# A change to a kernel

A Trainium2 kernel in raw Bass. Each change is traced through the code before it is run; then its result is given, and at the end why.

## The inputs

From the reference program:

~~~python
D_MODEL = 1024
BATCH = 1
SEQ = 256
DEPTH = 2
CHUNK = 64
Q_BLOCK = 128
N_A_LAYERS = DEPTH // 2
N_B_LAYERS = DEPTH - N_A_LAYERS
CONV_WIDTH = 31
D_FF = 4 * D_MODEL
N_HEADS = 8
QK_NOPE_DIM = 128
QK_ROPE_DIM = 64
QK_HEAD_DIM = QK_NOPE_DIM + QK_ROPE_DIM
V_HEAD_DIM = 128
Q_LORA_RANK = 384
KV_LORA_RANK = 256
ROPE_BASE = 10000.0
RMS_EPS = 1e-6
LN_EPS = 1e-5
HEAD_DIM = 64
ROPE_DIM = HEAD_DIM // 4
ROPE_THETA = 500000.0
N_FOX_HEADS = 8
N_DSA_HEADS = 8
N_MOBA_HEADS = D_MODEL // HEAD_DIM
DSA_KV_RANK = 128
DSA_NOPE_DIM = HEAD_DIM - ROPE_DIM
DSA_V_DIM = HEAD_DIM
N_IDX_HEADS = 4
IDX_DIM = 64
DSA_TOPK_MAX = 256
MOBA_BLOCK = 256
MOBA_TOPB_MAX = 3
D_FF_2 = 2816
CONV_WIDTH_2 = 3
MOBA_Q_CHUNK = 16
EPS = 1e-6
N_EVEN = (DEPTH + 1) // 2
N_ODD = DEPTH // 2
FOX_WIDTH = N_FOX_HEADS * HEAD_DIM
DSA_WIDTH = N_DSA_HEADS * HEAD_DIM
EVEN_IN_DIM = sum(EVEN_SIZES)
ODD_IN_DIM = 3 * N_MOBA_HEADS * HEAD_DIM
_drawn_inputs = setup_inputs
def setup_inputs(seed=0):
    out = dict(first_inputs(seed))
    for name, value in second_inputs(seed + 1).items():
        if name != "x":
            out[name + "_2"] = value
    return out
def setup_inputs(seed=0):
    import zlib
    import numpy as np
    out = dict(_drawn_inputs(seed))
    spreads = {}
    factors = {'conv_b_pw1': 2.865,
     'conv_ln_b': 2.749,
     'mla_q_norm_g': 3.315,
     'attn_norm_2': 8.0,
     'ffn_norm_2': 8.0,
     'final_norm_2': 2.91,
     'b_fox_f_2': 5.232,
     'g_ckv_2': 8.0,
     'w_uk_2': 2.951,
     'conv_b_2': 8.0}
    for name, (base, spread) in spreads.items():
        noise = np.random.default_rng([zlib.crc32(name.encode()), seed]).standard_normal(out[name].shape)
        drawn = base * np.exp(spread * noise) if base else spread * noise
        out[name] = __import__('jax').numpy.asarray(drawn.astype(out[name].dtype))
    for name, factor in factors.items():
        out[name] = (out[name] * factor).astype(out[name].dtype)
    return out
~~~

## The kernel

This version passes the check below. Parts that the changes do not touch are left out, as marked.

~~~python
from contextlib import ExitStack
import numpy as np
import concourse.bass as bass
from concourse import mybir
P = 128
D = 1024
T = 256
DC = D // P
TT = T // P
D_FF = 4096
FC = D_FF // P
# ... lines 12 to 17 stand in the diff
Q_RANK, KV_RANK = 384, 256
MOBA_HEADS = 16
HD = 64
ROPE2 = 16
IDX_HEADS = 4
TOPK = T // 4
CHUNK = 64
UNIT = 4096
HALF = UNIT // 2
SW = 256.0
SX = 4.0
SF = 1.0
INV = 1.0 / (SW * SX)
INVF = 1.0 / (SW * SF)
RMS_EPS = 1e-6
LN_EPS = 1e-5
MASKED = -1e30
TAKEN = -3e38
RING = 4
# ... lines 37 to 39 left out
SPAN = P + T
F32 = mybir.dt.float32
F16 = mybir.dt.float16
# ... lines 43 to 45 left out
STREAM = [("pw1", 4), ("pw2", 2), ("ff1_0", 8), ("ff2_0", 8), ("kv", 1), ("dq", 1), ("ukv", 1), ("uq", 2),
          ("wo", 2), ("ff1_1", 8), ("ff2_1", 8), ("even", 6), ("oute", 2), ("up_0", 11), ("down_0", 8),
          ("odd", 6), ("outo", 2), ("up_1", 11), ("down_1", 8)]
FIRST = {}
UNITS = 0
for _name, _n in STREAM:
    FIRST[_name] = UNITS
    UNITS += _n
HALVES = 2 * UNITS
USED = {2 * FIRST["kv"] + 1: 3 * D - HALF, 2 * FIRST["dq"] + 1: 3 * D - HALF, 2 * FIRST["uq"]: 5 * Q_RANK,
        2 * FIRST["uq"] + 1: 5 * Q_RANK, 2 * FIRST["uq"] + 2: 2 * Q_RANK, 2 * FIRST["uq"] + 3: 1,
        2 * FIRST["even"] + 2: D + DC * (HEADS + IDX_HEADS), 2 * FIRST["even"] + 3: 1}
QUARTER = HALF // 4
SPREAD = {"mla": (1, 2 * FIRST["uq"] + 5, 2), "even": (0, 2 * FIRST["even"] + 12, 4), "moba": (0, 2 * FIRST["odd"] + 13, 3)}
def spread(kind, step, last):
    first, g, halves = SPREAD[kind]
    n = step - first
# ... lines 63 to 70 stand in the diff
VCOLS = 0
# ... lines 72 to 78 stand in the diff
for _name, _n in CONSTANTS:
    CCOL[_name] = CCOLS
    CCOLS += _n
NORMS = [("mix_pre_0", DC), ("mix_post_0", DC), ("ffn_pre_0", DC), ("ffn_post_0", DC), ("mix_pre_1", DC),
         ("kv_norm", KV_RANK // P), ("q_norm", Q_RANK // P), ("mix_post_1", DC), ("ffn_pre_1", DC),
         ("ffn_post_1", DC), ("attn_0", DC), ("g_ckv", 1), ("ffn2_0", DC), ("attn_1", DC), ("ffn2_1", DC),
         ("final", DC)]
NORM_AT = {}
NORM_CHUNKS = dict(NORMS)
for _i, (_name, _n) in enumerate(NORMS):
    NORM_AT[_name] = _i
def _starts(names):
    at, found = 0, {}
    for name in names:
        found[name] = at
        at += NORM_CHUNKS.get(name, DC)
    return found
LATE = ("ffn_pre_0", "mix_pre_1", "ffn_pre_1", "attn_0", "ffn2_0", "attn_1", "ffn2_1")
LATE_ADDED = ("ffn2_0", "attn_1", "ffn2_1")
POSTS = ("mix_post_0", "ffn_post_0", "mix_post_1", "ffn_post_1")
SCALE_AT = _starts(["mix_pre_0", "kv_norm", "q_norm", "g_ckv"])
# ... lines 100 to 111 stand in the diff
    c = np.zeros((P, CCOLS), np.float32)
    def put(name, value):
# ... lines 114 to 119 stand in the diff
        m = np.where(allowed, 0.0, MASKED)
        return np.concatenate([m[:P, :P], m[P:, :]], axis=1)
    put("mla_mask", spans(k // CHUNK <= q // CHUNK))
    put("causal", spans(k <= q))
    d = np.arange(P)
# ... lines 125 to 134 left out
    ang = np.arange(T, dtype=np.float32)[None, :] * inv[d % half][:, None]
    put("cos", np.cos(ang))
    put("sin", np.sin(ang) * np.where(d % ROPE < half, -1.0, 1.0)[:, None])
    put("upto", np.concatenate([(np.arange(P)[:, None] + t * P <= k) for t in range(TT)], axis=1))
    pick = np.zeros((P, HEADS))
    pick[0:HEADS] = pick[32:32 + HEADS] = np.eye(HEADS) * HD ** 0.5
# ... lines 141 to 147 stand in the diff
    return c
def conformer_mla_fox_dsa_moba_kernel(nc, w_stream, vec_dram, const_dram, x_dram, pos_dram, out_dram):
    with ExitStack() as ctx:
        def sb(name, shape, dt=F32):
            return ctx.enter_context(nc.sbuf_tensor(name, shape, dt))
        def sem(name):
            return ctx.enter_context(nc.semaphore(name))
        staged = sb("staged", [P, 2, UNIT])
        w_hi = sb("w_hi", [P, 2, UNIT], F16)
        w_lo = sb("w_lo", [P, 2, UNIT], F16)
        vec = sb("vec", [P, VCOLS])
# ... lines 159 to 163 left out
        x_hi = sb("x_hi", [P, DC, T], F16)
        x_lo = sb("x_lo", [P, DC, T], F16)
        f_hi = sb("f_hi", [P, FC, T], F16)
        f_lo = sb("f_lo", [P, FC, T], F16)
        qT = sb("qT", [P, 12, T])
        kT = sb("kT", [P, 9, T])
        val = f_lo[:, FC // 2:, :].rearrange("p c t -> p (c t)").bitcast(F32).rearrange("p (t d) -> p t d", t=TT)
        stat = sb("stat", [P, 5, T])
        tmp = sb("tmp", [P, 4, T])
# ... lines 173 to 177 left out
        probs = sb("probs", [P, 3, SPAN])
        probsT = sb("probsT", [P, 2, SPAN])
        peak = sb("peak", [P, 2, 8])
        idx = sb("idx", [P, 2, SPAN])
# ... lines 182 to 187 left out
        decay_q = xn
        decay_k = sb("decay_k", [P, T])
        ckvt = sb("ckvt", [P, TT, P])
# ... lines 191 to 205 stand in the diff
            return vec[:, VCOL[name] + i:VCOL[name] + i + n]
        def k(name, n=None):
            n = n or dict(CONSTANTS)[name]
            return cst[:, CCOL[name]:CCOL[name] + n]
# ... lines 210 to 212 left out
        landed = [sem("landed_0"), sem("landed_1")]
        hi_split = sem("hi_split")
        lo_split = sem("lo_split")
        squared = sem("squared")
# ... lines 217 to 234 stand in the diff
        normed_rows = sem("normed_rows")
        x_hi_ready = sem("x_hi_ready")
        x_lo_ready = sem("x_lo_ready")
        act_step = sem("act_step")
        dve_step = sem("dve_step")
        h_ready = {n: sem(f"h_ready_{n}") for n in ("mix_0", "ffn_0", "mix_1", "ffn_1", "oute", "down_0",
                                                   "outo", "down_1")}
        product = {n: sem(f"{n}_product") for n, _ in STREAM}
        drained = {n: sem(f"{n}_drained") for n, _ in STREAM if n not in h_ready}
# ... lines 244 to 248 left out
        stored = sem("stored")
        glu = sem("glu")
        conv_ready = sem("conv_ready")
# ... lines 252 to 258 stand in the diff
        f_lo_ready = [sem(f"f_lo_ready_{i}") for i in range(2)]
        g_first = [sem(f"g_first_{i}") for i in range(2)]
        g_normed = [sem(f"g_normed_{i}") for i in range(2)]
# ... lines 262 to 310 left out
        KINDS = {
            "mla": dict(heads=HEADS, latent=HEADS, terms=mla_terms, mask=lambda hd: k("mla_mask"), pair=False,
                        scale=float(NOPE + ROPE) ** -0.5, v=lambda hd, t: val[:, t, P * hd:P * hd + P]),
# ... lines 314 to 316 left out
            "moba": dict(heads=MOBA_HEADS, latent=MOBA_HEADS, terms=moba_terms, mask=lambda hd: k("causal"), pair=True,
                         scale=HD ** -0.5, v=lambda hd, t: val[:, t, HD * hd:HD * hd + HD]),
# ... lines 319 to 344 left out
        def _(sp):
            sp.dma_start(h[:], x_dram).then_inc(x_loaded, 16)
            early = CCOL["mla_mask"]
            sp.dma_start(cst[:, 0:early], const_dram[:, 0:early]).then_inc(loaded, 16)
            sp.dma_start(vec[:], vec_dram).then_inc(loaded, 16)
            def load(u, s):
                sp.dma_start(staged[:, s:s + 1, :], w_stream[bass.ds(u, 1)].rearrange("u p n -> p u n")).then_inc(
                    landed[s], 16)
            for e in range(2):
                half = slice(HALF * e, HALF * e + HALF)
                sp.dma_start(staged[:, 0, half], w_stream[0, :, half]).then_inc((landed_early, landed[0])[e], 16)
            load(1, 1)
            sp.dma_start(cst[:, early:], const_dram[:, early:]).then_inc(late_loaded, 16)
            sp.dma_start(posi[:], pos_dram).then_inc(late_loaded, 16)
            def stream(first, end, columns):
                def unit(i, u):
                    sp.wait_ge(lo_split, i * 4 + (2 * u - 2))
                    sp.dma_start(staged[:, u % 2:u % 2 + 1, 0:columns],
                                 w_stream[bass.ds(i * 2 + u, 1), :, 0:columns].rearrange("u p n -> p u n")).then_inc(
                        landed[u % 2], 16)
                with sp.Fori(0, (end - first) // 2) as i:
                    unit(i, first)
# ... lines 367 to 373 stand in the diff
                at = down + dict(STREAM)[f"down_{layer}"]
                stream(down, at, D_FF2)
            for c in range(DC):
                sp.wait_ge(out_written, c + 1)
                sp.dma_start(out_dram[:, c, :], xn[:, c, :]).then_inc(stored, 16)
            sp.wait_ge(stored, 16 * DC)
        @block.tensor
        def _(pe):
            def weights(s, o, n):
                return w_hi[:, s, o:o + n], w_lo[:, s, o:o + n]
            def features(out, s, o, kc, xh, xl, fresh=None):
                for c in range(kc):
                    if fresh:
                        fresh(c)
                    wh, wl = weights(s, o + P * c, P)
                    pe.matmul(out, wh, xh[:, c, :], start=(c == 0), stop=False)
                    pe.matmul(out, wh, xl[:, c, :], start=False, stop=False)
                    last = pe.matmul(out, wl, xh[:, c, :], start=False, stop=(c == kc - 1))
                return last
            def part(name, s, first, end, kc, xh, xl, c):
# ... lines 394 to 418 left out
            def arrived(g):
                pe.wait_ge(lo_split, g + 1)
# ... lines 421 to 467 left out
            def linear(name, per_unit, xh, xl, fresh=None, done=0):
                u0 = FIRST[name]
                n = 0
                for u in range(u0, u0 + dict(STREAM)[name]):
                    for j in range(per_unit):
                        if n >= done:
                            if j in (0, (per_unit + 1) // 2) or n == done:
                                arrived(2 * u + (j >= (per_unit + 1) // 2))
                            features(ps[:, bank(name, n), 0:T], u % 2, j * DC * P, DC, xh, xl,
                                     fresh if n == 0 else None).then_inc(product[name], 1)
                        n += 1
# ... lines 479 to 485 left out
            def attention(kind, start=0, stop=None, behind=None):
# ... lines 487 to 490 left out
                for i in range(start, length(kind) + BEHIND_LAG[kind] if behind else stop or length(kind)):
# ... lines 492 to 514 left out
                    if 0 <= hd < H:
# ... lines 516 to 531 left out
                        pe.matmul(o[:, P:T], spec["v"](hd, 1), pT[:, T:SPAN], start=False, stop=True).then_inc(s["out"], 1)
                    hd = i - OUT_LAG - UP_LAG
                    if latent <= hd < H:
# ... lines 535 to 539 left out
                        pe.matmul(ps[r:r + 64, c % 2, 0:T], v("w_uv2", HD * (hd - latent), HD), tmp[:, hd % 2, :], start=True,
                                  stop=True).then_inc(o_up, 1)
            pe.wait_ge(dve_step, 2)
            keep_warm(7)
            pe.wait_ge(loaded, 32)
# ... lines 545 to 578 stand in the diff
            last.then_inc(ln_summed, 1)
            keep_warm(9)
            together("pw2", 3, x_hi, x_lo, normed("layer_norm"))
            linear("pw2", 4, x_hi, x_lo, done=3)
            sums("mix_post_0")
            keep_warm(9)
            def mlp(layer):
                one, two = f"ff1_{layer}", f"ff2_{layer}"
                u0 = FIRST[one]
                def hidden_chunk(i, n):
                    s, j = n // 4, n % 4
                    if j % 2 == 0:
                        pe.wait_ge(lo_split, i * 4 + (2 * (u0 + s) + j // 2 + 1))
                    wait_from(pe, drained[one], i * 8 + (n + 1 - RING))
                    features(ps[:, n % RING, 0:T], (u0 + s) % 2, j * DC * P, DC, x_hi, x_lo).then_inc(product[one], 1)
# ... lines 594 to 600 left out
                pe.wait_ge(drained[one], FC - RING + 2)
# ... lines 602 to 766 left out
            def glu_mlp(layer):
                up, down = f"up_{layer}", f"down_{layer}"
                u0, units = FIRST[up], dict(STREAM)[up]
                def unit(i, s):
                    for j in range(2):
# ... lines 772 to 774 left out
                        first = isinstance(i, int) and i == 0 and n == 0
# ... lines 776 to 832 left out
        def _(act):
# ... lines 834 to 843 left out
            def quarter(g, q):
                o = HALF * (g % 2) + QUARTER * q
                act.wait_ge(landed[g // 2 % 2], 16 * (g // 4 + 1))
                ins = act.activation(w_hi[:, g // 2 % 2, o:o + QUARTER], staged[:, g // 2 % 2, o:o + QUARTER], ACT.Copy,
                                     scale=SW)
# ... lines 849 to 854 left out
            def root(name):
                late = name in LATE
                act.wait_ge(summed, NORM_AT[name] + 1)
                act.activation(stat[:, 0, :], STAT, ACT.Sqrt, bias=k("input_eps" if late else "rms_eps"),
                               scale=(INV ** -2 if late else 1.0) / (P * NORM_CHUNKS[name])).then_inc(rooted, 1)
            def begin(name, dst, ready, i, c, ahead=0):
                act.wait_ge(ready, i * 2 + (c + 1 + ahead))
                at = bass.ds(i * 2 + c, 1)
                act.activation(dst[:, at, :], h[:, at, :], ACT.Copy,
                               scale=vec[:, bass.ds(i * 2 + (VCOL["kv_in" if name == "mix_pre_1" else name] + c), 1)]
# ... lines 865 to 890 left out
            def attention(kind, start=0, stop=None):
                spec, s = KINDS[kind], A[kind]
                H, latent = spec["heads"], spec["latent"]
                for i in range(start, stop or length(kind)):
# ... lines 895 to 905 left out
                    if 0 <= hd < H:
# ... lines 907 to 909 left out
                        act.activation(probsT[:, hd % 2, :], ps[:, (6, 2)[hd % 2], 0:SPAN], ACT.Copy).then_inc(
                            s["probsT"], 1)
                    hd = i - OUT_LAG - 1
                    if latent <= hd < H:
# ... lines 914 to 916 left out
                        act.activation(tmp[:, hd % 2, :], ps[:, (7, 3)[hd % 2], 0:T], ACT.Copy).then_inc(o_lat, 1)
                    for c, b, hd in ended(kind, i):
# ... lines 919 to 922 left out
                        act.activation(x_hi[:, c, :], ps[:, b, 0:T], ACT.Copy, scale=SX).then_inc(s["o_hi"], 1)
# ... lines 924 to 928 left out
            for g in range(2):
                split(g)
            his("mix_pre_0", x_hi)
# ... lines 932 to 983 stand in the diff
            act.wait_ge(ln_summed, 2)
            act.activation(stat[:, 2, :], STAT, ACT.Sqrt, bias=k("ln_eps"), scale=1.0 / D).then_inc(ln_rooted, 1)
            for c in range(DC + 1):
                if c < DC:
                    act.wait_ge(ln_scaled, c + 1)
                    act.activation(xn[:, c, :], xn[:, c, :], ACT.Silu, bias=v("ln_b", c), scale=v("ln_g", c)).then_inc(
                        act_step, 1)
                if c:
                    act.wait_ge(act_step, c)
                    act.activation(x_hi[:, c - 1, :], xn[:, c - 1, :], ACT.Copy, scale=SX).then_inc(x_hi_ready, 1)
# ... lines 994 to 996 left out
            def mlp(layer):
# ... lines 998 to 1002 left out
                def hidden_chunk(i, n):
                    r = tmp[:, n % 2:n % 2 + 1, :]
                    if n % 2 == 1:
                        act.wait_ge(product[one], i * 8 + (n + 1))
# ... lines 1007 to 1011 left out
                    act.activation(f_hi[:, bass.ds(i * 8 + n, 1), :], r, ACT.Square, scale=SF ** 0.5).then_inc(
# ... lines 1013 to 1018 left out
                if layer == 0:
                    act.wait_ge(tables, 1)
                    act.activation(tmp[:, 2, :], tmp[:, 0, :], ACT.Sin).then_inc(sines, 1)
                    act.activation(tmp[:, 3, :], tmp[:, 0, :], ACT.Sin, scale=0.5).then_inc(sines, 1)
                u0, units = FIRST[two], dict(STREAM)[two]
                def unit(i, s):
                    act.wait_ge(product[two], i * 2 + (s + 1))
# ... lines 1026 to 1030 left out
                    unit(i, 1)
                unit(units // 2 - 1, 0)
                root(f"ffn_post_{layer}")
            def last_halves(name, e):
# ... lines 1035 to 1041 stand in the diff
                begin("mix_pre_1", f_hi, h_ready["ffn_0"], 0, c)
            last_halves("ff2_0", 1)
            root("mix_pre_1")
            u0 = FIRST["kv"]
            act.wait_ge(product["kv"], 2)
            split(2 * u0 + 4)
            squares("kv_norm", kT, lambda c: act.wait_ge(drained["kv"], c + 1))
            act.wait_ge(product["kv"], 3)
            split(2 * u0 + 5)
            u0 = FIRST["dq"]
            def square_latent(n):
                act.wait_ge(drained["dq"], n + 1)
                act.activation(sq[:, n, :], qT[:, n, :], ACT.Square).then_inc(squared, 1)
# ... lines 1055 to 1059 left out
            act.wait_ge(product["dq"], 3)
# ... lines 1061 to 1094 left out
            def weighted(i):
# ... lines 1096 to 1098 left out
                act.activation(scores[:, i % 2, :], ps[:, 4 + i % 2, 0:SPAN], ACT.Relu,
                               scale=float(HD) ** -0.5 * float(IDX_HEADS) ** -0.5).then_inc(dots_relu, 1)
# ... lines 1101 to 1142 left out
            def glu_mlp(layer, last_stage):
# ... lines 1144 to 1149 left out
                def pair(i, n, parts=(True, True)):
# ... lines 1151 to 1156 left out
                    if old:
                        act.wait_ge(u_drained[layer], i * 4 + n)
                        act.activation(f_hi[:, bass.ds(i * 4 + (n - 1), 1), :], tmp[:, 3 - j:4 - j, :], ACT.Copy,
                                       scale=SF).then_inc(p_hi_ready[layer], 1)
# ... lines 1161 to 1163 left out
                    if new:
                        act.wait_ge(drained[up], i * 4 + (n + 1))
                        wait_from(act, u_drained[layer], i * 4 + (n - 1))
                        act.activation(tmp[:, j, :], pad[:, j, 0:T], ACT.Identity,
                                       bias=vec[:, bass.ds(i * 4 + (VCOL[f"b_cv_{layer}"] + n), 1)],
                                       scale=vec[:, bass.ds(i * 4 + (VCOL[f"taps2_{layer}"] + n), 1)]).then_inc(
# ... lines 1170 to 1213 left out
            behind("outo", "ffn2_1")
            glu_mlp(1, True)
            root("final")
# ... lines 1217 to 1234 stand in the diff
                    pool.wait_ge(squared, at + c + 1)
                    if c > 1:
                        pool.wait_ge(pool_added, base + c - 1)
                    pool.tensor_tensor(stat[:, 4, :], sq[:, 0, :] if c == 1 else stat[:, 4, :], sq[:, c, :],
                                       ALU.add).then_inc(pool_added, 1)
            def scale_gates(layer):
                pool.wait_ge(inverted, NORM_AT[f"ffn2_{layer}"] + 1)
                with pool.Fori(0, GC // 2) as i:
                    for j in range(2):
                        pool.wait_ge(g_silu[layer], i * 2 + (j + 1))
                        pool.tensor_tensor(tmp[:, j, :], tmp[:, j, :], LATE_SCALE, ALU.mult).then_inc(g_normed[layer], 1)
# ... lines 1246 to 1254 left out
            def add_to_h(name, ready):
                for c in range(DC):
                    pool.wait_ge(m_scaled, DC * POSTS.index(name) + c + 1)
# ... lines 1258 to 1281 left out
        def _(dve):
            steps = [0]
            def step(ins):
                steps[0] += 1
                ins.then_inc(dve_step, 1)
                return steps[0]
            def chain(ins):
                dve.wait_ge(dve_step, step(ins))
# ... lines 1290 to 1312 left out
            def scale(name, src, gain, dst):
# ... lines 1314 to 1345 left out
                        dve.tensor_scalar(m[:, n, :], ps[:, n % RING, 0:T], INV, v("b_pw2", n), ALU.mult,
                                          ALU.add).then_inc(drained[name], 1)
# ... lines 1348 to 1376 left out
            def quarter(g, q):
# ... lines 1378 to 1380 left out
                ins = dve.scalar_tensor_tensor(w_lo[at], staged[at], SW, w_hi[at], ALU.mult, ALU.subtract)
# ... lines 1382 to 1412 left out
            def angles():
# ... lines 1414 to 1426 left out
                dve.tensor_scalar(tmp[:, 0, :], sq[:, 1, :], 3.1415925, -3.1415925, ALU.min, ALU.max).then_inc(tables, 1)
                dve.wait_ge(sines, 2)
                step(dve.tensor_scalar(sin2[:], tmp[:, 2, :], k("sign2"), None, ALU.mult))
                chain(dve.tensor_tensor(cos2[:], tmp[:, 3, :], tmp[:, 3, :], ALU.mult))
                chain(dve.tensor_scalar(cos2[:], cos2[:], -2.0, 1.0, ALU.mult, ALU.add))
            dve.memset(pad[:], 0.0)
# ... lines 1433 to 1502 stand in the diff
                    dve.tensor_tensor(conv[:, c, :], conv[:, c, :], stat[:, 1, :], ALU.mult).then_inc(ln_scaled, 1)
                if c >= 3:
# ... lines 1505 to 1511 stand in the diff
                u0 = FIRST[one]
                split(2 * u0 + 2)
                invert(f"ffn_pre_{layer}")
                dve.wait_ge(inverted, NORM_AT[f"ffn_pre_{layer}"] + 1)
                def hidden_low(i, n):
# ... lines 1517 to 1519 left out
                    dve.scalar_tensor_tensor(f_lo[:, at, :], f, SF, f_hi[:, at, :], ALU.mult, ALU.subtract).then_inc(
                        f_lo_ready[layer], 1)
                def hidden_chunk(i, n):
                    dve.wait_ge(product[one], i * 8 + (n + 1))
# ... lines 1524 to 1607 left out
            bias = v("b_fox", 0, HEADS)
# ... lines 1609 to 1678 left out
            def glu_mlp(layer):
# ... lines 1680 to 1685 left out
                def pair(i, n, parts=(True, True)):
# ... lines 1687 to 1698 left out
                    if new:
                        taps = [vec[:, bass.ds(i * 4 + (VCOL[f"taps2_{layer}"] + GC * q + n), 1)] for q in range(TAPS2)]
# ... lines 1701 to 1770 left out
def stream_of(a):
    out = np.zeros((UNITS, P, UNIT), np.float32)
    def put(name, unit, at, blocks):
        for b in blocks:
            out[FIRST[name] + unit, :, at:at + b.shape[1]] = b
            at += b.shape[1]
    def fill(name, chunks, per_unit, first=0):
# ... lines 1778 to 1783 left out
    first, gate = woven(a["conv_w_pw1"][0])
# ... lines 1785 to 1824 left out
def vectors_of(a):
    out = np.zeros((P, VCOLS), np.float32)
    def put(name, value):
        x = np.asarray(value, np.float32).reshape(-1, P).T
        out[:, VCOL[name]:VCOL[name] + x.shape[1]] = x
    for layer in range(2):
        for name in ("mix_pre", "mix_post", "ffn_pre", "ffn_post"):
            put(f"{name}_{layer}", a[f"{name}_g"][layer])
        put(f"attn_{layer}", a["attn_norm_2"][layer])
# ... lines 1834 to 1845 stand in the diff
    out[:, VCOL["w_uv2"]:VCOL["w_uv2"] + HEADS * HD] = a["w_uv_2"][0].reshape(P, HEADS * HD)
    return out
def kernel(**inputs):
# ... lines 1849 to 1859 left out
    args = [nc.dram_tensor(n, x.shape, mybir.dt.from_np(x.dtype), kind="ExternalInput").ap() for n, x in arrays.items()]
    args.append(nc.dram_tensor("out", (P, DC, T), F32, kind="ExternalOutput").ap())
# ... lines 1862 to 1864 left out
~~~

## The check

Each version is built for the chip and then run in the instruction-level simulator with its race detector on. The run must end, and the outputs must be finite and agree with the reference within bounds. A version can fail by a data race, a semaphore race, a deadlock, NaN or inf, wrong values, a read of memory that it has not written, or a refusal by the build. The simulator fills memory that was never written with NaN and refuses most reads of bytes that still belong to an earlier tile.

## Change 1, to the kernel above

~~~diff
--- before.py
+++ after.py
@@ -12,6 +12,13 @@
 D_FF2 = 2816
 GC = D_FF2 // P
 TAPS = 31
+PACK = 4
+PACKS = 8
+CPART = P // PACK
+U_LEN = T + PACK * (PACKS - 1)
+U_PAD = T + 32
+U_RING = 4
+SHIFTED = 16 * PACK * PACK
 TAPS2 = 3
 HEADS = 8
 NOPE, ROPE = 128, 64
@@ -63,8 +70,8 @@
     return [(g + q // 4, q % 4) for q in range(max(n, 0), 4 * halves if last else min(n + 1, 4 * halves))]
 SCALED_GAINS = ("ffn_pre_0", "mix_pre_1", "kv_in", "ffn_pre_1", "attn_0", "ffn2_0", "attn_1", "ffn2_1")
 VECTORS = [*((_name, DC) for _name in SCALED_GAINS), ("mix_pre_0", DC), ("mix_post_0", DC), ("mix_post_1", DC),
-           ("ffn_post_0", DC), ("ffn_post_1", DC), ("b_pw1", 2 * DC), ("taps", TAPS * DC),
-           ("b_dw", DC), ("ln_g", DC), ("ln_b", DC), ("b_pw2", DC), ("q_norm", Q_RANK // P), ("kv_norm", KV_RANK // P),
+           ("ffn_post_0", DC), ("ffn_post_1", DC), ("b_dw", DC), ("b_pw1", 2 * DC), ("taps", PACKS * PACK * DC),
+           ("ln_g", DC), ("ln_b", DC), ("b_pw2", DC), ("q_norm", Q_RANK // P), ("kv_norm", KV_RANK // P),
            ("final", DC), ("g_ckv", 1), ("taps2_0", TAPS2 * GC), ("taps2_1", TAPS2 * GC), ("b_cv_0", GC),
            ("b_cv_1", GC), ("b_fox", HEADS), ("w_uk2", 4 * P), ("w_uv2", HEADS * HD)]
 VCOL = {}
@@ -72,7 +79,7 @@
 for _name, _n in VECTORS:
     VCOL[_name] = VCOLS
     VCOLS += _n
-CONSTANTS = [("ident", P), ("ones", P), ("rms_eps", 1), ("input_eps", 1), ("ln_eps", 1), ("mla_mask", SPAN),
+CONSTANTS = [("copies", CPART * PACK), ("ones", P), ("rms_eps", 1), ("input_eps", 1), ("ln_eps", 1), ("mla_mask", SPAN), ("ident", P),
              ("causal", SPAN), ("swap", P), ("swap2", P), ("cos", T), ("sin", T), ("upto", TT * T), ("pick", HEADS), ("freq2", 1), ("sign2", 1)]
 CCOL = {}
 CCOLS = 0
@@ -100,12 +107,6 @@
 SQUARE_AT = _starts(["mix_pre_0", "ffn_pre_0", "mix_pre_1", "kv_norm", "q_norm", "ffn_pre_1", "attn_0", "g_ckv", "ffn2_0",
                      "attn_1", "ffn2_1"])
 ADDED_AT = _starts(["mix_post_0", "ffn_post_0", "mix_post_1", "ffn_post_1", "final"])
-CONV_VECTOR = (0, 2, 4)
-CONV_POOL = (1, 6)
-CONV_TENSOR = (3, 5, 7)
-SHARED = {CONV_TENSOR[-1]: 9, CONV_POOL[-1]: 5}
-TENSOR_TAPS = TAPS * len(CONV_TENSOR) - SHARED[CONV_TENSOR[-1]]
-POOL_TAPS = (TAPS - 1) * len(CONV_POOL) - SHARED[CONV_POOL[-1]]
 SPLIT_AT = _starts(["mix_pre_0", "layer_norm", "ffn_pre_0", "mix_pre_1", "kv_norm", "q_norm", "ffn_pre_1", "attn_0",
                     "ffn2_0", "attn_1", "ffn2_1"])
 def constants():
@@ -114,6 +115,8 @@
         value = np.asarray(value, np.float32)
         c[:value.shape[0], CCOL[name]:CCOL[name] + value.shape[1]] = value
     put("ident", np.eye(P))
+    part = np.arange(P) % CPART
+    put("copies", np.repeat(part[:, None] == np.arange(CPART)[None, :], PACK, axis=1))
     put("ones", np.ones((P, P)))
     q, k = np.arange(T)[:, None], np.arange(T)[None, :]
     def spans(allowed):
@@ -141,7 +144,7 @@
     put("pick", pick)
     put("rms_eps", np.full((P, 1), RMS_EPS))
     put("input_eps", np.full((P, 1), RMS_EPS / INV ** 2))
-    put("ln_eps", np.full((P, 1), LN_EPS))
+    put("ln_eps", np.full((P, 1), LN_EPS / INV ** 2))
     freq = np.float32(500000.0) ** (-np.arange(0, ROPE2, 2, dtype=np.float32) / np.float32(ROPE2))
     put("freq2", np.where(turned, freq[d % half2], 0.0)[:, None])
     put("sign2", np.where(turned, np.where(d % HD < half2, -1.0, 1.0), 0.0)[:, None])
@@ -191,15 +194,18 @@
         late_col = sb("late_col", [P, TT])
         LATE_SCALE = stat[:, 2, :]
         g_in = (f_hi[:, FC - DC:FC], f_lo[:, FC - DC:FC])
-        u_pad = f_hi[:].rearrange("p c t -> p (c t)").bitcast(F32)[:, 0:DC * (TAPS - 1 + T)].rearrange(
-            "p (c t) -> p c t", c=DC)
         conv = xn
-        diags = [f_lo[:].rearrange("p c t -> p (c t)").bitcast(F32), qT[:].rearrange("p c t -> p (c t)")]
-        DIAGS = (FC * T // 2 + 12 * T) // P
-        def diagonal(n):
-            n %= DIAGS
-            first = FC * T // 2 // P
-            return diags[0][:, P * n:P * n + P] if n < first else diags[1][:, P * (n - first):P * (n - first) + P]
+        def pack_weights(b):
+            return b[:].rearrange("p c t -> p (c t)").rearrange("p (c q m r) -> p c q m r", c=DC, q=PACKS, r=PACK)
+        pack_hi, pack_lo = pack_weights(f_hi), pack_weights(f_lo)
+        glu_parts = probs[:].rearrange("p b n -> p (b n)").bitcast(F16).rearrange("p (b h t) -> p b h t", b=U_RING, h=2)
+        U_SIZE = PACK * 2 * U_LEN
+        shifted = [b[:].rearrange("p c t -> p (c t)").bitcast(F16)[:, U_SIZE * i:U_SIZE * (i + 1)].rearrange(
+            "p (r h t) -> p r h t", r=PACK, h=2) for b in (qT, kT) for i in range(2)]
+        idx16 = idx[:].rearrange("p b n -> p (b n)").bitcast(F16)
+        TAP_COLS = PACKS * PACK * DC
+        taps_hi, taps_lo, copies16 = (idx16[:, 0:TAP_COLS], idx16[:, TAP_COLS:2 * TAP_COLS],
+                                      idx16[:, 2 * TAP_COLS:2 * TAP_COLS + CPART * PACK])
         ps = ctx.enter_context(nc.psum_tensor("ps", [P, 8, 512], F32))
         STAT = ps[:, 7, 0:T]
         def v(name, i=0, n=1):
@@ -217,18 +223,17 @@
         m_squared = sem("m_squared")
         m_added = sem("m_added")
         x_loaded = sem("x_loaded")
+        tables_made = sem("tables_made")
+        pack_built = sem("pack_built")
+        u_hi_ready = sem("u_hi_ready")
+        u_lo_ready = sem("u_lo_ready")
+        u_shifted = [sem(f"u_shifted_{b}") for b in range(U_RING)]
         conv_product = sem("conv_product")
-        conv_added = sem("conv_added")
-        conv_started = sem("conv_started")
-        pool_diag = sem("pool_diag")
-        act_diag = sem("act_diag")
-        diag_used = sem("diag_used")
-        conv_drained = sem("conv_drained")
+        conv_half = sem("conv_half")
         summed = sem("summed")
         inverted = sem("inverted")
         rooted = sem("rooted")
         scaled = sem("scaled")
-        gains_scaled = sem("gains_scaled")
         pool_added = sem("pool_added")
         col_turned = sem("col_turned")
         col_ready = sem("col_ready")
@@ -252,7 +257,6 @@
         ln_summed = sem("ln_summed")
         ln_centred = sem("ln_centred")
         ln_squared = sem("ln_squared")
-        ln_inverted = sem("ln_inverted")
         ln_rooted = sem("ln_rooted")
         ln_scaled = sem("ln_scaled")
         f_hi_ready = [sem(f"f_hi_ready_{i}") for i in range(2)]
@@ -367,7 +371,21 @@
                     unit(i, first + 1)
                 if (end - first) % 2:
                     unit(0, end - 1)
-            at = 2
+            def spread_glu(c):
+                sp.wait_ge(u_lo_ready, c + 1)
+                if c >= U_RING:
+                    sp.wait_ge(conv_product, c - U_RING + 1)
+                for j in range(PACK):
+                    for r in range(PACK):
+                        sp.dma_start(shifted[c % U_RING][CPART * j:CPART * j + CPART, r, :, :],
+                                     glu_parts[CPART * r:CPART * r + CPART, c % U_RING, :, j:j + U_LEN]).then_inc(u_shifted[c % U_RING], 16)
+            for u in range(2, 8):
+                sp.wait_ge(lo_split, 2 * u - 2)
+                sp.dma_start(staged[:, u % 2, :], w_stream[u]).then_inc(landed[u % 2], 16)
+                if 3 <= u < 7:
+                    spread_glu(2 * u - 6)
+                    spread_glu(2 * u - 5)
+            at = 8
             for layer in range(2):
                 down = FIRST[f"down_{layer}"]
                 stream(at, down, UNIT)
@@ -545,34 +563,45 @@
             sums("mix_pre_0")
             keep_warm(8)
             together("pw1", 2, x_hi, x_lo, normed("mix_pre_0"))
-            linear("pw1", 4, x_hi, x_lo, done=2)
-            def mean(chunks, ends=False):
-                for n, c in enumerate(chunks):
-                    if c in CONV_VECTOR:
-                        pe.wait_ge(conv_ready, CONV_VECTOR.index(c) + 1)
-                    elif c in SHARED:
-                        pe.wait_ge(conv_ready, len(CONV_VECTOR) + 1 + list(SHARED).index(c))
-                    elif c in CONV_POOL:
-                        pe.wait_ge(conv_added, (CONV_POOL.index(c) + 1) * (TAPS - 1))
-                    else:
-                        pe.wait_ge(conv_drained, CONV_TENSOR.index(c) + 1)
-                    last = pe.matmul(STAT, k("ones"), conv[:, c, :], start=(c == 1), stop=(ends and n == len(chunks) - 1))
-                if ends:
+            def glu_chunk(j):
+                u, s = FIRST["pw1"] + j // 2, (FIRST["pw1"] + j // 2) % 2
+                for e in range(2):
+                    n = 2 * j + e
+                    if e == 0:
+                        arrived(2 * u + j % 2)
+                    if j >= 2:
+                        pe.wait_ge((drained["pw1"], glu)[e], j - 1)
+                    features(ps[:, n % RING, 0:T], s, n % 4 * DC * P, DC, x_hi, x_lo).then_inc(product["pw1"], 1)
+            def conv_chunk(c):
+                b = 4 + c % 3
+                pe.wait_ge(u_shifted[c % U_RING], SHIFTED * (c // U_RING + 1))
+                pe.wait_ge(pack_built, 2 * c + 2)
+                if c >= 3:
+                    pe.wait_ge(conv_ready, c - 2)
+                u = shifted[c % U_RING]
+                for q in range(PACKS):
+                    for r in range(PACK):
+                        o = ps[CPART * r:CPART * r + CPART, b, :].rearrange("p (h t) -> p h t", h=2)
+                        pe.matmul(o, pack_hi[:, c, q, :, r], u[:, r, :, PACK * q:PACK * q + T], start=(q == 0), stop=False)
+                    for r in range(PACK):
+                        last = pe.matmul(ps[CPART * r:CPART * r + CPART, b, 0:T], pack_lo[:, c, q, :, r],
+                                         u[:, r, 0, PACK * q:PACK * q + T], start=False, stop=(q == PACKS - 1))
+                last.then_inc(conv_product, 1)
+            def mean(c):
+                pe.wait_ge(conv_ready, c + 1)
+                last = pe.matmul(STAT, k("ones"), conv[:, c, :], start=(c == 0), stop=(c == DC - 1))
+                if c == DC - 1:
                     last.then_inc(ln_summed, 1)
-            for q, c in enumerate(CONV_TENSOR):
-                pe.wait_ge(glu, c + 1)
-                count = min(TAPS, TENSOR_TAPS - TAPS * q)
-                for tap in range(count):
-                    n = TAPS * q + tap
-                    if n < DIAGS:
-                        pe.wait_ge(pool_diag, n + 1)
-                    else:
-                        pe.wait_ge(act_diag, n - DIAGS + 1)
-                    pe.matmul(ps[:, 4 + q, 0:T], diagonal(n), u_pad[:, c, tap:tap + T], start=(tap == 0),
-                              stop=(tap == count - 1)).then_inc(diag_used, 1)
-                if q == 1:
-                    mean((1, 3, 0, 2))
-            mean((5, 4, 7, 6), True)
+            for j in range(1, DC):
+                glu_chunk(j)
+                if j >= 2:
+                    conv_chunk(j - 2)
+            conv_chunk(DC - 2)
+            for c in range(DC - 2):
+                mean(c)
+            conv_chunk(DC - 1)
+            mean(DC - 2)
+            mean(DC - 1)
             for c in range(DC):
                 pe.wait_ge(ln_squared, c + 1)
                 last = pe.matmul(STAT, k("ones"), sq[:, c, :], start=(c == 0), stop=(c == DC - 1))
@@ -932,52 +961,29 @@
             for g in range(2, 4):
                 split(g)
             act.wait_ge(loaded, 32)
-            todo = [(c, tap) for c in CONV_POOL for tap in range(TAPS - SHARED.get(c, 0))]
-            def taps(count, chunks):
-                for _ in range(count):
-                    if not todo or todo[0][0] >= chunks:
-                        return
-                    c, tap = todo.pop(0)
-                    if tap == 0:
-                        act.wait_ge(glu, c + 1)
-                        act.activation(conv[:, c, :], u_pad[:, c, 0:T], ACT.Identity, bias=v("b_dw", c),
-                                       scale=v("taps", c)).then_inc(conv_started, 1)
-                        continue
-                    n = CONV_POOL.index(c) * (TAPS - 1) + tap - 1
-                    if n >= 4:
-                        act.wait_ge(conv_added, n - 3)
-                    act.activation(tmp[:, n % 4, :], u_pad[:, c, tap:tap + T], ACT.Copy,
-                                   scale=v("taps", DC * tap + c)).then_inc(conv_product, 1)
+            def conv_second(c):
+                act.wait_ge(conv_product, c + 1)
+                act.activation(conv[:, c, :], ps[:, 4 + c % 3, T:2 * T], ACT.Identity, bias=v("b_dw", c)).then_inc(
+                    conv_half, 1)
             u0 = FIRST["pw1"]
+            act.wait_ge(tables_made, 1)
             for j in range(DC):
                 act.wait_ge(product["pw1"], 2 * j + 1)
                 if j >= 2:
                     act.wait_ge(glu, j - 1)
                 act.activation(m[:, 2 * (j % 2), :], ps[:, 2 * j % RING, 0:T], ACT.Sigmoid, bias=v("b_pw1", DC + j),
                                scale=INV).then_inc(drained["pw1"], 1)
+                act.wait_ge(glu, j + 1)
+                if j >= U_RING:
+                    act.wait_ge(u_shifted[j - U_RING], SHIFTED)
+                act.activation(glu_parts[:, j % U_RING, 0, TAPS - 1:TAPS - 1 + T], m[:, 2 * (j % 2) + 1, :], ACT.Copy,
+                               scale=INV * SX).then_inc(u_hi_ready, 1)
                 act.wait_ge(product["pw1"], 2 * j + 2)
-                act.activation(m[:, 2 * (j % 2) + 1, :], ps[:, (2 * j + 1) % RING, 0:T], ACT.Identity,
-                               bias=v("b_pw1", j), scale=INV).then_inc(drained["pw1"], 1)
                 split(2 * u0 + j + 4)
-                if j:
-                    taps(4, j)
-            made = DIAGS
-            for q, c in enumerate(CONV_TENSOR):
-                while made < min(TAPS * (q + 2) + DIAGS // 2, TENSOR_TAPS):
-                    act.wait_ge(diag_used, made - DIAGS + 1)
-                    act.activation(diagonal(made), k("ident"), ACT.Copy,
-                                   scale=v("taps", DC * (made % TAPS) + CONV_TENSOR[made // TAPS])).then_inc(act_diag, 1)
-                    made += 1
-                    if made % 2:
-                        taps(1, DC)
-                if q == len(CONV_TENSOR) - 1:
-                    taps(TAPS * len(CONV_POOL), DC)
-                    break
-                if q:
-                    taps(6, DC)
-                act.wait_ge(diag_used, TAPS * (q + 1))
-                act.activation(conv[:, c, :], ps[:, 4 + q, 0:T], ACT.Identity, bias=v("b_dw", c)).then_inc(
-                    conv_drained, 1)
+                if j >= 3:
+                    conv_second(j - 3)
+            for c in range(DC - 3, DC):
+                conv_second(c)
             for c in range(DC):
                 act.wait_ge(ln_centred, c + 1)
                 act.activation(sq[:, c, :], conv[:, c, :], ACT.Square).then_inc(ln_squared, 1)
@@ -1035,7 +1041,6 @@
                 u = FIRST[name] + dict(STREAM)[name] - 1
                 act.wait_ge(product[name], dict(STREAM)[name])
                 split(2 * u + e + 4)
-            act.wait_ge(gains_scaled, 1)
             mlp(0)
             last_halves("ff2_0", 0)
             for c in range(DC):
@@ -1217,18 +1222,13 @@
         @block.gpsimd
         def _(pool):
             pool.wait_ge(loaded, 32)
-            for n in range(DIAGS):
-                pool.tensor_scalar(diagonal(n), k("ident"), v("taps", DC * (n % TAPS) + CONV_TENSOR[n // TAPS]), None,
-                                   ALU.mult).then_inc(pool_diag, 1)
-            n = 0
-            for q, c in enumerate(CONV_POOL):
-                pool.wait_ge(conv_started, q + 1)
-                for tap in range(1, TAPS - SHARED.get(c, 0)):
-                    pool.wait_ge(conv_product, n + 1)
-                    if tap > 1:
-                        pool.wait_ge(conv_added, n)
-                    pool.tensor_tensor(conv[:, c, :], conv[:, c, :], tmp[:, n % 4, :], ALU.add).then_inc(conv_added, 1)
-                    n += 1
+            pool.wait_ge(tables_made, 4)
+            for c in range(DC):
+                for taps, packed in ((taps_hi, pack_hi), (taps_lo, pack_lo)):
+                    w = taps[:, PACKS * PACK * c:PACKS * PACK * (c + 1)].rearrange("p (q r) -> p q r", q=PACKS)
+                    pool.tensor_tensor(packed[:, c, :, :, :], w.unsqueeze(2).to_broadcast([P, PACKS, CPART, PACK]),
+                                       copies16.rearrange("p (m r) -> p m r", r=PACK).unsqueeze(1).to_broadcast(
+                                           [P, PACKS, CPART, PACK]), ALU.mult).then_inc(pack_built, 1)
             def add_squares(name):
                 base, at = (DC - 1) * LATE_ADDED.index(name), SQUARE_AT[name]
                 for c in range(1, DC):
@@ -1433,70 +1433,47 @@
             dve.memset(logf_rows[:], 0.0)
             chain(dve.memset(decay_k[:], 0.0))
             step(dve.memset(decay_k[32:DECAY, :], 1.0))
-            step(dve.memset(u_pad, 0.0))
+            step(dve.memset(probs[:], 0.0))
             dve.wait_ge(loaded, 32)
             at = slice(VCOL[SCALED_GAINS[0]], VCOL[SCALED_GAINS[-1]] + DC)
-            dve.tensor_scalar(vec[:, at], vec[:, at], SX, None, ALU.mult).then_inc(gains_scaled, 1)
+            dve.tensor_scalar(vec[:, at], vec[:, at], SX, None, ALU.mult)
+            at = slice(VCOL["b_dw"], VCOL["b_pw1"] + DC)
+            dve.tensor_scalar(vec[:, at], vec[:, at], 1.0 / INV, None, ALU.mult).then_inc(tables_made, 1)
+            dve.tensor_copy(copies16, k("copies")).then_inc(tables_made, 1)
+            dve.tensor_scalar(taps_hi, v("taps", 0, TAP_COLS), SW, None, ALU.mult).then_inc(tables_made, 1)
+            dve.wait_ge(tables_made, 3)
+            dve.scalar_tensor_tensor(taps_lo, v("taps", 0, TAP_COLS), SW, taps_hi, ALU.mult, ALU.subtract).then_inc(tables_made, 1)
             invert("mix_pre_0")
             split(0)
             scale("mix_pre_0", h, "mix_pre_0", (x_hi, x_lo))
             for g in range(1, 4):
                 split(g)
-            share = m[:, 4, :]
-            lanes, waiting, behind_tap = [], [*CONV_VECTOR, *SHARED], {}
-            def taps(count, chunks):
-                for _ in range(count):
-                    while len(lanes) < 2 and waiting and waiting[0] < chunks:
-                        c = waiting.pop(0)
-                        lanes.append([c, TAPS - SHARED[c] if c in SHARED else 0])
-                    if not lanes:
-                        return
-                    c, tap = lanes[0]
-                    at = share if c == CONV_POOL[-1] else conv[:, c, :]
-                    if c not in behind_tap:
-                        dve.wait_ge(glu, c + 1)
-                        taken = u_pad[:, c, tap:tap + T]
-                        behind_tap[c] = step(
-                            dve.tensor_scalar(at, taken, v("taps", DC * tap + c), None, ALU.mult) if at is share else
-                            dve.tensor_scalar(at, taken, v("taps", DC * tap + c), v("b_dw", c), ALU.mult, ALU.add))
-                    else:
-                        dve.wait_ge(dve_step, behind_tap[c])
-                        ins = dve.scalar_tensor_tensor(at, u_pad[:, c, tap:tap + T], v("taps", DC * tap + c), at, ALU.mult,
-                                                       ALU.add)
-                        if tap < TAPS - 1 or c not in CONV_VECTOR:
-                            behind_tap[c] = step(ins)
-                        else:
-                            ins.then_inc(conv_ready, 1)
-                    lanes[0][1] += 1
-                    if tap == TAPS - 1:
-                        lanes.pop(0)
-                    else:
-                        lanes.append(lanes.pop(0))
+            def conv_first(c):
+                dve.wait_ge(conv_half, c + 1)
+                dve.tensor_tensor(conv[:, c, :], conv[:, c, :], ps[:, 4 + c % 3, 0:T], ALU.add).then_inc(conv_ready, 1)
             u0 = FIRST["pw1"]
+            dve.wait_ge(tables_made, 1)
             for j in range(DC):
-                dve.wait_ge(drained["pw1"], 2 * j + 2)
-                dve.tensor_tensor(u_pad[:, j, TAPS - 1:TAPS - 1 + T], m[:, 2 * (j % 2), :], m[:, 2 * (j % 2) + 1, :],
-                                  ALU.mult).then_inc(glu, 1)
+                dve.wait_ge(drained["pw1"], j + 1)
+                dve.wait_ge(product["pw1"], 2 * j + 2)
+                dve.scalar_tensor_tensor(m[:, 2 * (j % 2) + 1, :], ps[:, (2 * j + 1) % RING, 0:T], v("b_pw1", j),
+                                         m[:, 2 * (j % 2), :], ALU.add, ALU.mult).then_inc(glu, 1)
+                dve.wait_ge(u_hi_ready, j + 1)
+                dve.scalar_tensor_tensor(glu_parts[:, j % U_RING, 1, TAPS - 1:TAPS - 1 + T], m[:, 2 * (j % 2) + 1, :],
+                                         INV * SX, glu_parts[:, j % U_RING, 0, TAPS - 1:TAPS - 1 + T], ALU.mult,
+                                         ALU.subtract).then_inc(u_lo_ready, 1)
                 split(2 * u0 + j + 4)
-                if j:
-                    taps(7, j)
-            taps(TAPS * DC, DC)
-            dve.wait_ge(dve_step, max(behind_tap.values()))
-            dve.wait_ge(diag_used, TENSOR_TAPS)
-            c = CONV_TENSOR[-1]
-            dve.tensor_tensor(conv[:, c, :], conv[:, c, :], ps[:, 4 + len(CONV_TENSOR) - 1, 0:T], ALU.add).then_inc(
-                conv_ready, 1)
-            dve.wait_ge(conv_added, POOL_TAPS)
-            c = CONV_POOL[-1]
-            dve.tensor_tensor(conv[:, c, :], conv[:, c, :], share, ALU.add).then_inc(conv_ready, 1)
+                if j >= 3:
+                    conv_first(j - 3)
+            for c in range(DC - 3, DC):
+                conv_first(c)
             dve.wait_ge(ln_summed, 1)
-            dve.wait_ge(conv_ready, len(CONV_VECTOR) + len(SHARED))
+            dve.wait_ge(conv_ready, DC)
             chain(dve.tensor_scalar(stat[:, 0, :], STAT, 1.0 / D, None, ALU.mult))
             for c in range(DC):
                 dve.tensor_tensor(conv[:, c, :], conv[:, c, :], stat[:, 0, :], ALU.subtract).then_inc(ln_centred, 1)
             dve.wait_ge(ln_rooted, 1)
-            dve.reciprocal(stat[:, 1, :], stat[:, 2, :]).then_inc(ln_inverted, 1)
-            dve.wait_ge(ln_inverted, 1)
+            chain(dve.reciprocal(stat[:, 1, :], stat[:, 2, :]))
             dve.wait_ge(ln_centred, DC)
             for c in range(DC + 3):
                 if c < DC:
@@ -1505,7 +1482,7 @@
                     x_lows("layer_norm", c - 3, (x_hi, x_lo))
             into_m("pw2", "mix_post_0")
             invert("mix_post_0")
-            dve.wait_ge(gains_scaled, 1)
+            dve.wait_ge(tables_made, 1)
             post("mix_post_0", "ffn_pre_0", (x_hi, x_lo))
             def mlp(layer):
                 one, two = f"ff1_{layer}", f"ff2_{layer}"
@@ -1834,12 +1811,16 @@
         put(f"ffn2_{layer}", a["ffn_norm_2"][layer])
         put(f"taps2_{layer}", a["conv_w_2"][layer])
         put(f"b_cv_{layer}", a["conv_b_2"][layer])
-    for name, value in (("b_pw1", a["conv_b_pw1"]), ("taps", a["conv_w_dw"]), ("b_dw", a["conv_b_dw"]),
+    for name, value in (("b_pw1", a["conv_b_pw1"]), ("b_dw", a["conv_b_dw"]),
                         ("ln_g", a["conv_ln_g"]), ("ln_b", a["conv_ln_b"]), ("b_pw2", a["conv_b_pw2"]),
                         ("q_norm", a["mla_q_norm_g"]), ("kv_in", a["kv_in_g"]), ("kv_norm", a["kv_norm_g"]),
                         ("final", a["final_norm_2"]), ("g_ckv", a["g_ckv_2"])):
         put(name, value)
     out[:, VCOL["b_fox"]:VCOL["b_fox"] + HEADS] = a["b_fox_f_2"][0]
+    w = np.zeros((PACKS * PACK, D), np.float32)
+    w[:TAPS] = a["conv_w_dw"][0]
+    w = w.reshape(PACKS, PACK, DC, PACK, CPART).transpose(1, 4, 2, 0, 3)
+    out[:, VCOL["taps"]:VCOL["taps"] + PACKS * PACK * DC] = w.reshape(P, PACKS * PACK * DC)
     uk = np.zeros((HEADS, HD, P), np.float32)
     uk[:, ROPE2:, :] = a["w_uk_2"][0].transpose(1, 2, 0)
     out[:, VCOL["w_uk2"]:VCOL["w_uk2"] + 4 * P] = uk.reshape(4, P, P).transpose(1, 0, 2).reshape(P, 4 * P)
~~~

### Trace

**Step 1. Inventory.**
- Sizes: PACK 4, PACKS 8, CPART 32, U_LEN 284, U_PAD 288, U_RING 4, SHIFTED 256.
- VECTORS: `b_dw` now stands before `b_pw1`, and `taps` is 256 columns.
- CONSTANTS: `copies` is first; `ident` moves behind `mla_mask`, into the late load; `ln_eps` is divided by INV².
- Views: pack_hi/pack_lo over f_hi/f_lo, glu_parts over probs, shifted over qT/kT, and taps_hi, taps_lo and copies16 over idx.
- Semaphores: eight removed, nine added.
- SP: units 2..7 are loaded by hand with `spread_glu`, and `stream` starts at 8.
- PE: glu_chunk, conv_chunk (banks 4..6), mean (bank 7).
- ACT and DVE: new gate, u and conv drains. Pool: builds the packs.
- `vectors_of`: the taps are repacked.

**Step 2. View sizes.** f_hi holds 32·256 = 8192 f16, and 8·8·32·4 = 8192. probs holds 3·384 f32 = 2304 f16 = 4·2·288. U_SIZE is 4·2·284 = 2272. Two need 4544; qT has 6144 and kT has 4608. idx has 1536 f16 and uses 256+256+128 = 640. SBUF grows by 8 vec columns, 32 bytes.

**Step 3. Is the convolution right?** Weights are reshaped as (q,j,c,r,m) and transposed to (j,m,c,q,r), so partition 32j+m, column 32c+4q+r, holds tap 4q+j of channel 128c+32r+m. `copies` column 4m+r is one where partition % 32 == m. The DMA puts glu_parts[32r+m, t+j] at shifted[32j+m, r, t]. The matmul slices `PACK * q:PACK * q + T`, giving u[t+4q+j]. The output lands on partitions 32r.., which is the channel order. Tap 31 has weight zero. The left padding is 30 columns, as before.

**Step 4. Padding bytes.** `dve.memset(probs[:], 0.0)` covers everything. Data fills columns 30..285. The furthest DMA read is 3+284 = 287 columns, so it ends at column 286, still zero. Ring reuse rewrites only 30..285. The highest moving slice is 28+256 = 284 = U_LEN. No unwritten byte is read.

**Step 5. Scales.** Gate = sigmoid(ps·INV + b). The product is (ps + 1024·b)·gate, so INV·SX gives 4u, split into hi and lo. Weights carry 256, so conv carries 1024. The range `b_dw` to `b_pw1 + DC` covers b_dw and the first eight b_pw1 columns; the gate half stays unscaled. LN eps times 1024² matches the squares. Columns 0:T hold hi·hi + lo·hi and columns T:2T hold hi·lo; `conv_second` and `conv_first` add both, with the bias once.

**Step 6. PSUM groups.** Each `start=(q == 0)` matmul covers 512 columns of bank b on partitions 32r..32r+31, one quadrant. Do the four open groups clear each other? The Trainium skill's PSUM page limits the cleared zone to the bank times the written quadrants, so they are independent. The lo matmuls follow with start=False onto set bits. Columns T:2T never get a stop of their own; that page says last_mm has no observable effect on hardware. 2·256 = 512 fits one bank. The TensorE page allows outputs at 0/32/64/96.

**Step 7. Bank reuse.** c=3 reuses bank 4 after `conv_ready` ≥ 1, which follows the ACT read (conv_half) and the DVE read. c=7 (bank 5) waits for 5, which covers chunk 4. GLU banks: j=2 waits `drained` ≥ 1 for bank 0 (ACT reader) and `glu` ≥ 1 for bank 1 (DVE reader); j=7 waits for 6 and 6, covering chunk 5.

**Step 8. Weight slots.** `split(j + 4)` overwrites half j, used by features 2j and 2j+1. ACT and DVE both wait for `product["pw1"]` ≥ 2j+2 first. `arrived(2 * u + j % 2)` selects half j.

**Step 9. m buffers.** ACT writes gate slot 2(j%2) after `glu` ≥ j-1. DVE overwrites the value slot at j; its earlier ACT reader ended before `u_hi_ready` ≥ j-1, met in DVE iteration j-2. The DVE read of its own product follows `u_hi_ready` ≥ j+1, behind ACT's wait on `glu`.

**Step 10. DMA ring.** One chunk issues 16 DMAs, 16·16 = 256. For j=4, ACT waits u_shifted[0] ≥ 256 before rewriting slot 0; DVE follows through u_hi_ready. Chunk 4's DMAs wait `conv_product` ≥ 1, so PE has finished shifted[0]. Can chunk 4's increments satisfy a wait meant for chunk 0? They follow u_lo_ready 5 and conv_product 1, which lie behind both first-round waits. Only full totals are awaited.

**Step 11. Deadlock.** SP loads unit 3 at lo_split 4, then spreads 0 and 1, which need GLU 0 and 1 from unit 0 and, through split(4) at j=0, unit 2, already requested. Unit 4 needs lo_split 6, reached at DVE j=1. Spreads 2 and 3 follow; unit 5 needs 8, reached at j=3. Spread 4 needs u_lo_ready 5 and conv_product 1; neither waits for later SP work. split(8) at j=4 uses unit 4, already requested. Unit 6 needs 10, reached at j=5; spreads 6 and 7 need conv_product 3 and 4; split(11) uses unit 5. Unit 7 needs 12, reached at j=7. Last: conv_chunk(7) waits conv_ready 5, and mean(5) before it needs only conv_product 6. Streaming from 8 to down_0 = 64 is 28 pairs. No cycle appears.

**Step 12. Tables.** The gains scaling has no increment of its own; the next DVE instruction raises tables_made to 1. Is it covered? The PSUM page calls VectorE's queue strict FIFO and says engine-attached updates fire on completion, while the VectorE page says the next op does not start until the pipe empties unless it is not held, and warns about same-engine reads. The distant readers in ACT, and DVE's `post`, lie behind many further semaphore exchanges. taps_lo rereads taps_hi behind `wait_ge(tables_made, 3)`. Pool waits for 4. ACT's removed gains wait is replaced by its earlier wait on 1.

**Step 13. Pool operands.** Each is [P,8,32,4] in SBUF f16, three free dimensions with zero steps on inputs. That fits the three 3-D patterns. PE waits pack_built 2c+2, both packs of chunk c.

**Step 14. Late ident.** Its early Pool and ACT uses are removed. Later PE transposes and their late_loaded wait are in omitted lines; mla_mask and swap come from that same late load. The keep_warm body and any other use of drained["pw1"], now 8 increments instead of 16, are also unprinted.

**Step 15. LN.** mean(0) starts STAT and mean(7) stops it. DVE reads it after ln_summed; PE rewrites STAT after ln_squared, which follows ln_centred. `chain(reciprocal)` waits on its own step, replacing ln_inverted.

**Step 16. Weighing.** No printed line gives a fault. The riskiest new access is the ring reuse of glu_parts and shifted by DMA; `act.wait_ge(u_shifted[j - U_RING], SHIFTED)` and SP's `conv_product` wait close it. Residual risk is a builder rule on broadcast or column-tile operands, or a hidden use of ident. The forecast is a pass.

Verdict before the run: it passes the check (chance of passing: 80 in 100).

### Result

The version passed the check. It also gave the right result on a Trainium2 chip.

## Why change 1 passed

A near version failed with a data race:

~~~text
RaceCondition: Single-core race (core 0)
WRITE(w_hi) without proper synchronization with prior op READ(w_hi) which is PE instruction #70, but this WRITE is only synchronized with PE instructions through #68.
Prior Instruction I-445 :  PE Matmult out=[dt.float32@ps_set+512:[[4096, 128], [1, 256]]] in=[dt.float16@x_lo_set+1792:[[2048, 128], [1, 256]], dt.float16@w_hi_set+1920:[[8192, 128], [1, 128]]] start_tensor_calc=False stop_tensor_calc=False tile_size=(128, 128) tile_position=(0, 0) 
[cut]
~~~

From that version to this one:

~~~diff
--- before.py
+++ after.py
@@ -974,5 +974,4 @@
                 act.activation(m[:, 2 * (j % 2), :], ps[:, 2 * j % RING, 0:T], ACT.Sigmoid, bias=v("b_pw1", DC + j),
                                scale=INV).then_inc(drained["pw1"], 1)
-                split(2 * u0 + j + 4)
                 act.wait_ge(glu, j + 1)
                 if j >= U_RING:
@@ -980,4 +979,6 @@
                 act.activation(glu_parts[:, j % U_RING, 0, TAPS - 1:TAPS - 1 + T], m[:, 2 * (j % 2) + 1, :], ACT.Copy,
                                scale=INV * SX).then_inc(u_hi_ready, 1)
+                act.wait_ge(product["pw1"], 2 * j + 2)
+                split(2 * u0 + j + 4)
                 if j >= 3:
                     conv_second(j - 3)
@@ -1458,9 +1459,9 @@
                 dve.scalar_tensor_tensor(m[:, 2 * (j % 2) + 1, :], ps[:, (2 * j + 1) % RING, 0:T], v("b_pw1", j),
                                          m[:, 2 * (j % 2), :], ALU.add, ALU.mult).then_inc(glu, 1)
-                split(2 * u0 + j + 4)
                 dve.wait_ge(u_hi_ready, j + 1)
                 dve.scalar_tensor_tensor(glu_parts[:, j % U_RING, 1, TAPS - 1:TAPS - 1 + T], m[:, 2 * (j % 2) + 1, :],
                                          INV * SX, glu_parts[:, j % U_RING, 0, TAPS - 1:TAPS - 1 + T], ALU.mult,
                                          ALU.subtract).then_inc(u_lo_ready, 1)
+                split(2 * u0 + j + 4)
                 if j >= 3:
                     conv_first(j - 3)
~~~

The tightest place is recycling `w_hi` in the GLU loop. `split(2 * u0 + j + 4)` on ACT overwrites the half that two products read: with `n % 4 * DC * P`, products 2j and 2j+1 share one 2048-column half.

In this version ACT runs `act.wait_ge(product["pw1"], 2 * j + 2)` directly before the split, so the second product has finished reading.

The near version split right after the sigmoid, with only `product["pw1"], 2 * j + 1` met. Its message fits. Matmult I-445 (PE #70) reads `w_hi_set+1920` = 1024 + 896, product 1, contraction chunk 7, slot 0, with `x_lo_set+1792` = 7·256, into bank 1 (`ps_set+512`). The writer was ordered only through #68. The message does not name it; likely it is ACT's split(4) at j = 0, whose last quarter covers columns 1536 to 2047. The body of `together("pw1", 2, ...)` is left out; if it ends product 0 just before product 1's last three matmuls, that agrees with 68 against 70.

The deciding rule comes from the code and the message: a weight half may be overwritten only behind the completion of its last reader.

The trace in hindsight. The forecast was right. Step 8 decided the place the near version broke: it saw that half j serves features 2j and 2j+1 and that ACT and DVE both wait for 2j+2. Step 16 named ring reuse as riskiest instead.

Step 2 is false: "SBUF grows by 8 vec columns, 32 bytes." The new `copies` constant also adds 32·4 = 128 fp32 columns to `cst`, 512 bytes, so the growth is 544 bytes per partition.

The pass settles the doubt of step 16 about broadcast and column-tile operands. Step 14's late `ident` rested on left-out lines; the run showed no fault there.

To carry over. When a drain is split between two engines and a semaphore wait moves or disappears, check that each engine recycling a weight buffer still waits for the last product that reads that half, not merely the first.
